# A change to a kernel

A Trainium2 kernel in raw Bass. Each change is traced through the code before it is run; then its result is given, and at the end why.

## The inputs

From the reference program:

~~~python
D_MODEL = 1024
BATCH = 1
SEQ = 512
DEPTH = 1
DEC_BATCH = 8
DEC_SEQ = 4
PAST_LEN = 4096
PAGE_SIZE = 128
HEAD_DIM = 64
NSA_HEADS = 8
NSA_KV_GROUPS = 2
NSA_REP = NSA_HEADS // NSA_KV_GROUPS
NSA_N_BRANCH = 3
CMP_BLOCK = 32
CMP_STRIDE = 16
CMP_SPAN = CMP_BLOCK // CMP_STRIDE
CMP_HIDDEN = 128
SEL_BLOCK = 64
N_SEL = 16
NSA_WINDOW = 512
BLOCKS_PER_PAGE = PAGE_SIZE // SEL_BLOCK
DIL_CONFIGS = ((128, 1), (512, 4), (2048, 16))
N_DIL_GROUPS = 3
DIL_HEADS = 8
SGU_CHUNK = 128
SGU_GROUPS = 8
SGU_WIDTH = SGU_GROUPS * HEAD_DIM
D_FF = 4 * D_MODEL
N_BRANCHES = 3
NSA_Q_W = NSA_HEADS * HEAD_DIM
NSA_KV_W = NSA_KV_GROUPS * HEAD_DIM
DIL_W = DIL_HEADS * HEAD_DIM
COL_SPLITS = (NSA_Q_W, 2 * NSA_N_BRANCH * NSA_KV_W, NSA_N_BRANCH * NSA_HEADS, 3 * N_DIL_GROUPS * DIL_W, 2 * SGU_WIDTH, N_BRANCHES * D_MODEL)
D_IN = sum(COL_SPLITS)
SPLIT_POINTS = tuple(int(c) for c in np.cumsum(COL_SPLITS)[:-1])
BLOCK_Q = 128
SEL_Q_BLOCK = 32
FORCED_SCORE = 1e4
RMS_EPS = 1e-6
~~~

The reference program's inputs, by name, type and shape:

~~~text
x_prompt: float32 [1, 512, 1024]
x_sample: float32 [8, 4, 1024]
cache_cmp_kv: float32 [320, 1, 128, 2, 2, 64]
cache_sel_kv: float32 [320, 1, 128, 2, 2, 64]
cache_win_kv: float32 [8, 1, 512, 2, 2, 64]
cache_dil1_kv: float32 [8, 1, 128, 2, 8, 64]
cache_dil2_kv: float32 [8, 1, 512, 2, 8, 64]
cache_dil3_kv: float32 [8, 1, 2048, 2, 8, 64]
page_table: int32 [8, 32]
norm_mix_g: float32 [1, 1024]
w_in: float32 [1, 1024, 10008]
cmp_pe: float32 [1, 2, 32, 64]
cmp_w1: float32 [1, 2, 2048, 128]
cmp_b1: float32 [1, 2, 128]
cmp_w2: float32 [1, 2, 128, 64]
sgu_ln_g: float32 [1, 512]
sgu_ln_b: float32 [1, 512]
sgu_w: float32 [1, 8, 128, 128]
sgu_b: float32 [1, 8, 128]
w_branch_a: float32 [1, 512, 1024]
w_branch_b: float32 [1, 512, 1024]
w_branch_c: float32 [1, 512, 1024]
w_out: float32 [1, 1024, 1024]
norm_mlp_g: float32 [1, 1024]
w_up: float32 [1, 1024, 4096]
w_down: float32 [1, 4096, 1024]
norm_final_g: float32 [1024]
~~~

## The kernel

This version passes the check below. Parts that the changes do not touch are left out, as marked.

~~~python
from contextlib import ExitStack
import numpy as np
import concourse.bass as bass
from concourse import mybir
F32 = mybir.dt.float32
I32 = mybir.dt.int32
ALU = mybir.AluOpType
ACT = mybir.ActivationFunctionType
AX = mybir.AxisListType
P = 128
D = 1024
KD = D // P
SEQ = 512
B = 8
S = 4
NS = B * S
NT = SEQ + NS
HT = NT // 2
NI = SEQ // P
# ... lines 20 to 22 left out
DH = 64
G = 2
R = 4
SCALE = DH ** -0.5
# ... lines 27 to 30 left out
HID = 128
# ... lines 32 to 37 left out
GELU_C = 0.7978845608028654
GELU_A = 0.044715
RMS_EPS = 1e-6
LN_EPS = 1e-5
RING = 6
UNIT = KD * P
DILK = 128 + 512 + 512
WINS = (128, 512, 2048)
C_ID = 0
C_ONE = C_ID + P
C_EPS = C_ONE + P
# ... lines 49 to 56 left out
C_END = C_TRI + P
# ... lines 58 to 73 left out
    for at, d in ((C_MC, 1), (C_M4, 4), (C_M16, 16)):
# ... lines 75 to 85 left out
    at = np.arange(P)
# ... lines 87 to 111 left out
U_V = 0
# ... lines 113 to 133 left out
    at = 1304 + 4608
# ... lines 135 to 142 left out
    at = 1304 + 4608 + 1024
# ... lines 144 to 180 left out
class Chain:
    def __init__(self, eng, sem):
        self.eng, self.sem, self.n, self.base, self.per = eng, sem, 0, 0, 0
# ... lines 184 to 186 left out
    def link(self, ins):
        self.n += 1
        ins.then_inc(self.sem, 1)
        self.wait()
    def count(self, ins):
        self.n += 1
        ins.then_inc(self.sem, 1)
    def wait(self):
        at = self.base + self.n
        hold(self.eng, self.sem, at)
# ... lines 197 to 208 left out
def trunk(nc, t):
    ctx = ExitStack()
    with ctx:
        def sb(name, shape, stack=ctx, dt=F32):
            return stack.enter_context(nc.sbuf_tensor(name, shape, dt))
        def sem(name):
            return ctx.enter_context(nc.semaphore(name))
        banks = [ctx.enter_context(nc.psum_tensor(f"bank{i}", [P, 512], F32)) for i in range(8)]
        con = sb("con", [P, C_END])
        row = sb("row", [P, R_END])
        norm_g = sb("norm_g", [P, 3, KD])
        hT = sb("hT", [P, KD, NT])
        oaT = sb("oaT", [P, R, NT])
        obT = sb("obT", [P, 4, NT])
        ocT = sb("ocT", [P, 4, NT])
# ... lines 224 to 226 left out
        bgate = sb("bgate", [P, 2, 3])
        ident = con[:, C_ID:C_ID + P]
        ones = con[:, C_ONE:C_ONE + P]
        names = ("const_landed g_landed sq_ready ss_ready std_ready h_ready w_used "
                 "dve_chain act_chain bulk_done out_done store_done".split())
        sm = {n: sem(n) for n in names}
        x_landed = [sem(f"input_landed{k}") for k in range(KD)]
        w_landed = [sem(f"w_landed{i}") for i in range(RING)]
        MET[0] = sm["const_landed"]
        dve_chain = Chain(None, sm["dve_chain"])
        def ring_slot(wr, u):
            return wr[:, u % RING, :]
# ... lines 239 to 243 left out
        def bulk_copies(eng, n):
            for name, b in bulk[sent["n"]:sent["n"] + n]:
                src, dst = t["cache_" + name], t["new_" + name]
# ... lines 247 to 258 left out
        def load_units(sp, wr, u0, n):
            for u in range(u0, u0 + n):
                if u >= RING:
                    sp.wait_ge(sm["w_used"], u - RING + 1)
                sp.dma_start(ring_slot(wr, u), t["w"][u]).then_inc(w_landed[u % RING], 16)
        def unit_landed(eng, u, turn=0, per=0):
            hold(eng, w_landed[u % RING], turn * (per // RING * 16) + 16 * (u // RING + 1))
# ... lines 266 to 275 left out
        bias = sb("bias", [HID, 2], pc)
        xk = sb("xk", [P, KD * NT], pc)
        xT = xk[:, :].rearrange("p (k q) -> p k q", k=KD)
# ... lines 279 to 282 left out
        p1 = ExitStack()
        p12 = ExitStack()
        wr = sb("wring", [P, RING, UNIT], pR)
        PBUF = 3
# ... lines 287 to 290 left out
        att_d = sb("att_d", [P, PBUF, 3], pR)
        qaT = sb("qaT", [P, R, SEQ], p12)
# ... lines 293 to 298 stand in the diff
        gate_t = sb("gate_t", [24, NT], p1)
        uT = att[:, 0:4 * NT].rearrange("p (n q) -> p n q", n=4)
        vn = att[:, 4 * NT:4 * NT + (NI + 1) * 512].rearrange("p (i c) -> p i c", i=NI + 1)
        tmp = att[:, 5 * NT + 2560 - NT:5 * NT + 2560]
        tmp2 = att[:, 5 * NT + 2560:6 * NT + 2560]
        mean = sb("mean", [P, 1], p1)
        var = sb("var", [P, NI + 1], p1)
# ... lines 306 to 314 stand in the diff
        s_tr_read = sem("tr_read")
        s_gexp = sem("gate_tanh")
# ... lines 317 to 323 stand in the diff
        s_ln = sem("ln_centred")
        s_lnv = sem("ln_squares_summed")
        s_std = sem("ln_deviation")
# ... lines 327 to 360 stand in the diff
            for k in range(KD):
                pe.matmul(banks[n % 2][0:m, 0:HT], w[:, k * P:k * P + m], hT[:, k, 0:HT],
                          start=(k == 0), stop=(k == KD - 1))
            for k in range(KD):
# ... lines 365 to 370 stand in the diff
                sp.dma_start(con[:, 0:C_HEAD], t["con"][:, 0:C_HEAD]).then_inc(sm["const_landed"], 16)
# ... lines 372 to 378 stand in the diff
                             ).then_inc(s_sgl, 16)
                sp.dma_start(ln_gb[:, 1, :], t["ln_b"].to_broadcast([P, 512])
# ... lines 381 to 388 stand in the diff
                sp.dma_start(w2[:, :, :], t["w2"]).then_inc(s_cw, 16)
                sp.dma_start(pe_t[:, :, :], t["pe_t"]).then_inc(s_cw, 16)
                sp.dma_start(b1[:, :], t["b1"]).then_inc(s_cw, 16)
                sp.wait_ge(s_t_read, 14)
# ... lines 393 to 416 stand in the diff
                bulk_copies(pool, 5)
            @block.scalar
            def _(act):
                ch = Chain(act, sm["act_chain"])
                for k in range(KD):
# ... lines 422 to 445 stand in the diff
                        act.wait_ge(s_uo, n)
                    else:
                        act.wait_ge(s_lnv, NI + 1)
                    bP, bS = banks[n % 2], banks[2 + n % 2]
                    act.activation(uT[:, n, 0:HT], bP[:, 0:HT], ACT.Copy)
                    act.activation(uT[:, n, HT:NT], bS[:, 0:HT], ACT.Copy)
                    act.activation(tmp[:, 0:HT], bP[:, 0:HT], ACT.Square)
                    act.activation(tmp[:, HT:NT], bS[:, 0:HT], ACT.Square).then_inc(s_t_read, 1)
                    act.wait_ge(s_gel2, 6 + n)
                    act.activation(tmp2[:, :], tmp2[:, :], ACT.Tanh, scale=GELU_C).then_inc(s_gel3, 1)
                act.activation(var[:, :], var[:, :], ACT.Sqrt, scale=1.0 / 512,
                               bias=con[:, C_EPS + 1:C_EPS + 2]).then_inc(s_std, 1)
                for n in range(10):
                    act.wait_ge(sm["w_used"], n + 9)
                    dst = qaT[:, n, :] if n < 4 else kvT[:, n - 4, :]
                    act.activation(dst[:, 0:HT], banks[n % 2][:, 0:HT], ACT.Copy).then_inc(s_t_read, 1)
                act.wait_ge(sm["w_used"], 19)
                act.activation(gate_t[:, 0:HT], banks[0][0:24, 0:HT], ACT.Tanh, scale=0.5)
                act.activation(gate_t[:, HT:NT], banks[2][0:24, 0:HT], ACT.Tanh,
                               scale=0.5).then_inc(s_t_read, 1)
            @block.vector
# ... lines 467 to 477 stand in the diff
                    dve.tensor_tensor(tmp2[0:m, 0:w], tmp2[0:m, 0:w], x, ALU.mult).then_inc(s_gel2, 1)
# ... lines 479 to 488 stand in the diff
                    ch.link(dve.tensor_scalar(v, v, 0.5, None, ALU.mult))
                    ch.link(dve.tensor_reduce(mean[0:m, 0:1], v, AX.X, ALU.add))
                    ch.link(dve.tensor_scalar(mean[0:m, 0:1], mean[0:m, 0:1], 1.0 / 512, None,
                                              ALU.mult))
                    dve.tensor_scalar(v, v, mean[0:m, 0:1], None, ALU.subtract).then_inc(s_ln, 1)
                for n in range(4):
                    dve.wait_ge(s_t_read, 1 + n)
                    inner(uT[:, n, :], P, NT)
                    dve.wait_ge(s_gel3, NI + 2 + n)
                    outer(uT[:, n, :], P, NT).then_inc(s_uo, 1)
                def a_tile(n):
                    dve.wait_ge(sm["w_used"], n + 9)
                    dst = qaT[:, n, :] if n < 4 else kvT[:, n - 4, :]
                    dstS = qaS[:, n, :] if n < 4 else kvS[:, n - 4, :]
                    dve.tensor_copy(dst[:, HT:SEQ], banks[2 + n % 2][:, 0:SEQ - HT])
                    dve.tensor_copy(dstS, banks[2 + n % 2][:, SEQ - HT:HT]).then_inc(s_t_readS, 1)
                a_tile(0)
                dve.wait_ge(s_sgl, 16 * 9)
                dve.wait_ge(s_std, 1)
                ch.link(dve.reciprocal(var[:, :], var[:, :]))
                for i in range(NI + 1):
# ... lines 510 to 514 left out
                    dve.tensor_tensor(v, v, ln_gb[0:m, 1, :], ALU.add).then_inc(s_v_ready, 1)
                    if i == 2:
                        a_tile(1)
                ch.count(dve.tensor_scalar(pt[:, :], pt[:, :], 0, LAST_PAGE, ALU.max, ALU.min))
                for h in range(8):
                    dve.tensor_tensor(wsT[:, h, :], wsT[:, h, :], con[:, C_TRI:C_TRI + P], ALU.mult)
                    last = dve.tensor_tensor(ws4[:, h, :], ws4[:, h, :], row[0:NS, R_SGU:R_SGU + NS],
# ... lines 522 to 526 left out
                for j in range(2):
                    dve.tensor_copy(v_nat[:, j, :, :].rearrange("p i d -> p (i d)"),
                                    banks[6 + j][:, :]).then_inc(s_tr_read, 1)
# ... lines 530 to 568 stand in the diff
                    if n >= 6:
                        pe.wait_ge(s_t_readS, n - 5)
                    last = t_tile(pe, wr, U_U + n, n, m=24 if n == 14 else P)
                    last.then_inc(sm["w_used"], 1)
                pe.wait_ge(s_t_read, 14)
                pe.wait_ge(s_t_readS, 10)
                for j, kv in enumerate((3, 5)):
                    for i in range(NI):
                        last = pe.transpose(banks[6 + j][:, i * P:i * P + P],
                                            kvT[:, kv, i * P:i * P + P], ident)
                last.then_inc(s_tr_ready, 1)
# ... lines 580 to 608 stand in the diff
        s_bias = sem("cmp_bias_summed")
        s_bias2 = sem("cmp_bias_ready")
        s_cx = sem("cmp_rows_ready")
# ... lines 612 to 643 left out
        def hidden_act(act, nseg, hidT, sqT, kv, n0):
            hold(act, s_hid, n0 + kv + 1)
            act.activation(hidT[:, kv, :, 0:nseg],
                           banks[0][:, 0:G * nseg].rearrange("p (g s) -> p g s", g=G),
                           ACT.Identity, bias=bias[:, kv:kv + 1]).then_inc(s_c1, 1)
            hold(act, s_c2, n0 + kv + 1)
            act.activation(sqT[:, kv, :, 0:nseg - 1], hidT[:, kv, :, 0:nseg - 1],
                           ACT.Square).then_inc(s_c3, 1)
        def tanh_act(act, nseg, inT, kv, n0):
            hold(act, s_c4, n0 + kv + 1)
            act.activation(inT[:, kv, :, 0:nseg - 1], inT[:, kv, :, 0:nseg - 1], ACT.Tanh,
                           scale=GELU_C).then_inc(s_c5, 1)
        def join_dve(dve, nseg, hidT, kv, n0):
            hold(dve, s_c1, n0 + kv + 1)
            h = hidT[:, kv, :, 0:nseg - 1]
            dve.tensor_tensor(h, h, banks[1][:, 0:G * nseg].rearrange(
                "p (g s) -> p g s", g=G)[:, :, 1:nseg], ALU.add).then_inc(s_c2, 1)
# ... lines 661 to 772 left out
        def tanh_unit_act(act, b, kv):
            act.wait_ge(s_hi, 2 * b + kv + 1)
            act.activation(hsq[:, :, 0:NC_S], hsq[:, :, 0:NC_S], ACT.Tanh,
                           scale=GELU_C * GELU_A).then_inc(s_ht, 1)
# ... lines 777 to 794 left out
        def project_act(act, b):
# ... lines 796 to 798 left out
            act.activation(vc[0:P - 1, b, 1, :], banks[7][0:P - 1, 256 + P:512], ACT.Copy,
                           scale=0.5).then_inc(s_h2r, 1)
# ... lines 801 to 828 left out
        def flip_short_pe(pe, n):
            r, hh, r0, i, w = place(n)
            pe.wait_ge(s_ptc, 3 * n + 1)
            pe.transpose(banks[2][0:NC_P, 0:P], att_T[n % PBUF][:, 2 * w:2 * w + NC_P],
                         ident).then_inc(s_tp, 1)
# ... lines 834 to 847 left out
        def exps_act(act, n):
# ... lines 849 to 851 left out
            for k, (o, ww) in enumerate(((2 * w, NC_P), (0, w), (w, w))):
                last = act.activation(T[:, o:o + ww], T[:, o:o + ww], ACT.Exp, scale=SCALE,
                                      bias=att_m[:, n % PBUF, k:k + 1],
                                      accum_out=att_d[:, n % PBUF, k:k + 1])
            last.then_inc(s_exp, 1)
        def copies_long_act(act, n):
# ... lines 858 to 860 left out
            for k in range(2):
                act.wait_ge(s_tp, 3 * n + k + 1)
                act.activation(att_pT[n % 2][:, 512 * k:512 * k + w], banks[2 + k][:, 0:w],
                               ACT.Copy).then_inc(s_ptc, 1)
        def copy_short_act(act, n):
            act.wait_ge(s_tp, 3 * n + 3)
            act.activation(att_pT[n % 2][0:NC_P, 1024:1024 + P], banks[2][0:NC_P, 0:P],
                           ACT.Copy).then_inc(s_ptc, 1)
# ... lines 869 to 885 left out
        def norm_dve(dve, ch, n):
# ... lines 887 to 896 left out
            ch.count(dve.tensor_scalar(c, c, d[:, 0:1], None, ALU.mult))
            ch.count(dve.tensor_scalar(T[:, 0:w], T[:, 0:w], d[:, 1:2], None, ALU.mult))
            dve.tensor_scalar(T[:, w:2 * w], T[:, w:2 * w], d[:, 2:3], None,
                              ALU.mult).then_inc(s_prob, 1)
        def turn_out(act, r):
            act.wait_ge(s_pv, NBLK * r + NBLK)
            act.activation(oaT[:, r, 0:SEQ], banks[4][:, :], ACT.Copy).then_inc(s_att, 1)
        with nc.Block() as block:
            @block.sync
            def _(sp):
                for c in range(CHUNKS):
# ... lines 908 to 913 stand in the diff
                hidden_act(act, nsegp, hidp, sqp, 0, 0)
                chunk_act(act, 0)
# ... lines 916 to 920 left out
                act.activation(kcP[:, :], banks[0][:, 0:NC_P], ACT.Copy, scale=0.5)
                act.activation(vcP[:, :], banks[1][0:NC_P, 0:P], ACT.Copy, scale=0.5).then_inc(s_ckr, 1)
# ... lines 923 to 942 left out
            def _(dve):
                ch = dve_chain.on(dve)
                for kv in range(2):
                    for g in range(G):
                        for j2 in range(2):
                            src = kvT[g * DH:g * DH + DH, kv, :].rearrange(
# ... lines 949 to 954 left out
                dve.sem_inc(s_bias2, 1)
# ... lines 956 to 979 left out
            def _(pe):
# ... lines 981 to 1079 left out
        def half_act(act, products):
            for n in products:
# ... lines 1082 to 1097 left out
                act.activation(gst3[:, g % 2, HT * hf:HT * hf + HT], banks[6 + hf][:, 0:HT], ACT.Tanh,
                               scale=0.5).then_inc(s_ev[hf], 1)
# ... lines 1100 to 1198 left out
        def mask3_dve(dve, ch, b, groups):
            t, i, w, wc, first, nt = step_of(b)
            for g in groups:
# ... lines 1202 to 1204 left out
                for hh in range(2):
# ... lines 1206 to 1209 left out
                    ins = dve.tensor_tensor(head(b, hh)[:, at:at + n], banks[bank + hh][:, 0:n], m,
# ... lines 1211 to 1269 left out
            def _(pool):
                bulk_copies(pool, len(bulk) - sent["n"])
            @block.scalar
            def _(act):
                fill = Fill()
                for b in range(-4, STEPS):
                    fill.step(b)
                    half_act(act, fill.take(4))
                    if b >= 0:
                        if b % 4 == 0:
                            for k in range(5):
                                turn_act(act, b, k)
                                half_act(act, fill.take(1))
                        for k in range(flip_groups(b)):
                            flip3_act(act, b, k)
                            half_act(act, fill.take(2))
                        half_act(act, fill.take(2))
                        if b + 1 < STEPS:
                            exp3_act(act, b + 1)
                        values3_act(act, b)
                    elif b == -1:
                        half_act(act, fill.take(14))
                        exp3_act(act, 0)
                    half_act(act, fill.take())
# ... lines 1294 to 1323 left out
            def _(pe):
                fill = Fill()
                for b in range(-4, STEPS):
                    fill.step(b)
                    more = -1 <= b < STEPS - 1
                    if more:
                        scores_ab_pe(pe, b + 1)
                    half_pe(pe, fill.take(4))
                    if b >= 0:
                        if b % 4 == 0:
                            for k in range(5):
                                turn_pe(pe, b, k)
                                half_pe(pe, fill.take(1))
                        for k in range(flip_groups(b)):
                            flip3_pe(pe, b, k)
                            half_pe(pe, fill.take(2))
                            if k == 0 and more:
                                scores_c_pe(pe, b + 1)
                        half_pe(pe, fill.take(2))
                        values3_pe(pe, b)
                    elif b == -1:
                        scores_c_pe(pe, 0)
                        half_pe(pe, fill.take(14))
                    half_pe(pe, fill.take())
# ... lines 1348 to 1813 left out
            def _(sp):
                def load_new(gg):
                    for g in range(3):
                        w = WINS[g]
                        sp.dma_start(dvn[S * g:S * g + S, :, :],
                                     t[f"new_dil{g + 1}"][GB * gg:GB * gg + GB, w - S:w, 512:1024]
                                     .rearrange("b s n -> s b n")).then_inc(s_dn, 16)
                for n in range(NQ):
                    load_quad(sp, mybir.EngineType.SP, 0, n)
                for k in range(2):
                    sp.dma_start(vnew[S * k:S * k + S, :, :], t["scr_v"][:, k, :].rearrange(
                        "(b s) n -> s b n", s=S)).then_inc(s_vn, 16)
                load_new(0)
                for n in range(NQ, len(QUADS)):
                    load_quad(sp, mybir.EngineType.SP, 0, n)
                    if n == SECOND + NQ + 1:
                        sp.wait_ge(s_dvv, 10)
                        load_new(1)
            @block.gpsimd
            def _(pool):
                for n in range(len(QUADS)):
                    load_quad(pool, mybir.EngineType.Pool, 1, n)
# ... lines 1836 to 1954 left out
        th = sb("th", [P, 3, 4 * HT], p6)
# ... lines 1956 to 2025 left out
        def residual_dve(dve, x, p, p1, scale, s_done, base, made, kept, s_last):
            u2, u3 = u7[:, 0, :], u7[:, 1, :]
            def add(out, a):
                if scale == 1.0:
                    ins = dve.tensor_tensor(out, a, out, ALU.add)
                else:
                    ins = dve.scalar_tensor_tensor(out=out, in0=a, scalar=scale, in1=out,
# ... lines 2033 to 2092 left out
        with nc.Block() as block:
            @block.sync
            def _(sp):
                def load_gates(f):
                    for h in range(2):
                        sp.dma_start(gm[:, f % GM, h, :], t["scr_gates"][2 * f + h]
                                     ).then_inc(s_gl[f % GM], 16)
                for x in range(3):
                    load_stream(sp, x)
                for f in range(2):
                    load_gates(f)
                for x in range(3, 6):
                    load_stream(sp, x)
                for f in range(2, GM):
                    load_gates(f)
                for x in range(6, 26):
                    sp.wait_ge(s_bu, x - 5 if x < 18 else 12 + (x - 18) // 2 + 1)
                    load_stream(sp, x)
                    if x < 14:
                        sp.wait_ge(s_br, 4 * (x - 5) + 1)
                        load_gates(x - 2)
                    if x < 14 and x >= 6 + 0:
                        sp.dma_start(x6[:, x - 6, :], t["xT"][:, x - 6, :]).then_inc(s_x6, 16)
            @block.scalar
            def _(act):
                for f in range(4):
                    act.wait_ge(s_bm, 6 * f + 1)
                    if f:
                        act.wait_ge(s_bs, 11 * (f - 1) + 3)
                    act.activation(u7[:, 4, :], prod_bank(f, 1), ACT.Copy).then_inc(s_bk, 1)
                    if f < 3:
                        act.wait_ge(s_bs, 11 * f + 11)
                        squares_act(act, f, 0)
            @block.vector
            def _(dve):
# ... lines 2128 to 2137 left out
                for f in range(12):
                    jp, i = f // 3, f % 3
                    dve.wait_ge(s_gl[f % GM], 16 + 32 * (f // GM + 1))
                    for q, (h, b) in enumerate(((0, 0), (1, 0), (0, 1), (1, 1))):
# ... lines 2142 to 2148 left out
                        if i:
                            dve.wait_ge(s_br, 4 * f + q + 1)
                            ins = dve.tensor_tensor(m, m, g, ALU.add)
# ... lines 2152 to 2221 left out
        rstd = th[:, 0, 0:NT]
# ... lines 2223 to 2273 left out
        with nc.Block() as block:
            @block.sync
            def _(sp):
                for v in range(3, 32):
                    sp.wait_ge(s_u7, v - 2)
                    for x in range(U7 + 2 * v, U7 + 2 * v + 2):
                        load_stream(sp, x)
                for hf in range(2):
                    for m in range(2 if hf == 0 else 4):
                        n = 4 if hf == 0 else 2
                        sp.wait_ge(sm["h_ready"], 3 * KD + KD * hf + n * m + n)
                        sp.dma_start(t["yT"][:, n * m:n * m + n, HT * hf:HT * hf + HT],
                                     hT[:, n * m:n * m + n, HT * hf:HT * hf + HT]
                                     ).then_inc(sm["out_done"], 16)
            @block.scalar
            def _(act):
                def root(n, hf, bank):
                    act.wait_ge(sm["ss_ready"], 2 * n + hf)
                    act.activation(rstd[:, HT * hf:HT * hf + HT], bank[:, 0:HT], ACT.Sqrt,
                                   scale=1.0 / D, bias=con[:, C_EPS:C_EPS + 1]
                                   ).then_inc(sm["std_ready"], 1)
                for hf in range(2):
                    root(1, hf, banks[4 + hf])
                for n, at in enumerate(FIRST):
                    act.wait_ge(s_pr, n + 1) if n < 3 else act.wait_ge(s_u7, 1)
                    act.activation(u7[:, at, :], first_bank(at), ACT.Relu).then_inc(s_ar, 1)
                for i in range(1, 16):
                    act.wait_ge(s_pr, up_made(i, 1))
                    if i > 1:
                        act.wait_ge(s_rd, up_read(i - 1, 2))
                    act.activation(u7[:, 4, :], prod_bank7(i, 1), ACT.Copy).then_inc(s_ar, 1)
                for jp in range(4):
                    act.wait_ge(s_dp, DP + 6 * jp + 1)
                    if jp == 0:
                        act.wait_ge(s_rd, up_read(15, 2))
                    act.activation(u7[:, 4, :], prod_bank7(16 + jp, 1), ACT.Copy).then_inc(s_ar, 1)
                    act.wait_ge(s_dr, DR + 11 * jp + 11)
                    if jp < 3:
                        squares_act(act, jp, 1)
                for hf in range(2):
                    root(2, hf, banks[hf])
            @block.vector
            def _(dve):
# ... lines 2317 to 2371 left out
                for i in range(1, 16):
                    g, k = i // 4, i % 4
                    p = {n: prod_bank7(i, n) for n in ORDER}
                    u2, u3, c1, c2, p1 = (u7[:, n, :] for n in range(5))
# ... lines 2376 to 2429 left out
            def _(pe):
                pair_landed(pe, 0)
                for hf in range(2):
                    for k in range(KD):
                        pe.wait_ge(sm["h_ready"], KD + KD * hf + k + 1)
# ... lines 2435 to 2494 left out
        with nc.Block() as block:
            @block.sync
            def _(sp):
                sp.wait_ge(sm["out_done"], 48 + 16 * 6)
                sp.wait_ge(sm["store_done"], 256)
                sp.wait_ge(sm["bulk_done"], 16 * sent["n"])
_OUTS = [("yT", (P, KD, NT)), ("kvT", (P, 6, SEQ)), ("kvS", (P, 6, NS)), ("dilT", (4, P, 6, SEQ)),
         ("new_win", (B, 512, 256)), ("new_dil1", (B, 128, 1024)), ("new_dil2", (B, 512, 1024)),
         ("new_dil3", (B, 2048, 1024)), ("sgu_v", (NS, 512))]
# ... lines 2504 to 2510 stand in the diff
       ("dil_k12", (B, 4, 2, P, 512)), ("dil_v", (B, P, 9, 512)),
       ("cache_win", (B, 512, 256)), ("cache_dil1", (B, 128, 1024)), ("cache_dil2", (B, 512, 1024)),
       ("cache_dil3", (B, 2048, 1024))]
DEBUG = []
def kernel(x_prompt, x_sample, cache_cmp_kv, cache_sel_kv, cache_win_kv, cache_dil1_kv,
# ... lines 2516 to 2521 left out
    x = np.concatenate([f(x_prompt)[0], f(x_sample).reshape(NS, D)], 0)
    con, row = shape_constants()
    a = {
        "xT": x.reshape(NT, KD, P).transpose(2, 1, 0),
        "con": con, "row": row,
        "norm_g": np.stack([f(norm_mix_g)[0], f(norm_mlp_g)[0], f(norm_final_g)]
# ... lines 2528 to 2530 left out
        "ln_g": f(sgu_ln_g), "ln_b": f(sgu_ln_b),
        "wsT": f(sgu_w)[0].transpose(2, 0, 1),
# ... lines 2533 to 2539 stand in the diff
        "b1": f(cmp_b1)[0].T,
        **sample_caches(f(cache_cmp_kv)[:, 0], f(cache_sel_kv)[:, 0], f(cache_win_kv)[:, 0],
# ... lines 2542 to 2579 left out
~~~

## The check

Each version is built for the chip and then run in the instruction-level simulator with its race detector on. The run must end, and the outputs must be finite and agree with the reference within bounds. A version can fail by a data race, a semaphore race, a deadlock, NaN or inf, wrong values, a read of memory that it has not written, or a refusal by the build. The simulator fills memory that was never written with NaN and refuses most reads of bytes that still belong to an earlier tile.

## Change 1, to the kernel above

~~~diff
--- before.py
+++ after.py
@@ -293,6 +293,8 @@
         kvT = sb("kvT", [P, 6, SEQ], p12)
         v_nat = sb("v_nat", [P, 2, NI, P], p12)
         gate_n = sb("gate_n", [P, NI, 24], p12)
+        newn = sb("newn", [NS, 4, P], p12)
+        gate_s = sb("gate_s", [NS, 24], p12)
         def sq(k):
             return oaT[:, k, :] if k < 4 else obT[:, k - 4, :]
         rstd = sb("rstd", [P, NT], p1)
@@ -306,9 +308,8 @@
         ln_gb = sb("ln_gb", [P, 2, 512], p1)
         wsT = sb("wsT", [P, 8, P], p1)
         ws4 = sb("ws4", [NS, 8, NS], p1)
-        bs = sb("bs", [2, 4, P + NS], p1)
-        half = sb("half", [2, P], p1)
-        newn = sb("newn", [NS, 4, P], p1)
+        bs = sb("bs", [P, 4, P + NS], p1)
+        rcol = sb("rcol", [P, NI + 1], p1)
         s_t_read = sem("t_read")
         s_t_readS = sem("t_readS")
         s_tr_ready = sem("tr_ready")
@@ -317,7 +318,10 @@
         s_gate = sem("gate_ready")
         s_uo = sem("u_ready")
         s_vz = sem("v_bank_ready")
-        s_vz_read = sem("v_bank_read")
+        s_vz_read = sem("v_rows_scaled")
+        s_gel0 = sem("v_rows_squared")
+        s_xg = sem("input_weighted")
+        s_rr = sem("deviations_turned")
         s_gel1 = sem("gelu_square")
         s_gel2 = sem("gelu_inner")
         s_gel3 = sem("gelu_tanh")
@@ -327,34 +331,28 @@
         s_v_ready = sem("v_ready")
         s_ws = sem("spatial_weights_ready")
         s_mix = sem("mixed_ready")
-        s_mix_read = sem("mixed_read")
         s_rows = sem("gate_rows_landed")
         s_scr = sem("scratch_written")
         s_sgl = sem("sgu_landed")
         s_cw = sem("cmp_weights_landed")
         s_stat = sem("rows_written")
-        def rms_act(act, ch, src, sqb, n, rstd, squares=True):
-            for k in range(KD if squares else 0):
-                act.activation(sqb(k), src[:, k, :], ACT.Square).then_inc(sm["sq_ready"], 1)
-            act.wait_ge(sm["ss_ready"], n + 1)
+        def squares_pe(pe, k):
+            pe.wait_ge(sm["sq_ready"], k + 1)
             for hf in range(2):
-                last = act.activation(rstd[:, HT * hf:HT * hf + HT], banks[hf][:, 0:HT], ACT.Sqrt,
-                                      scale=1.0 / D, bias=con[:, C_EPS:C_EPS + 1])
-            last.then_inc(sm["std_ready"], 1)
-        def rms_pe(pe, sqb, n):
-            for k in range(KD):
-                pe.wait_ge(sm["sq_ready"], KD * n + k + 1)
-                for hf in range(2):
-                    last = pe.matmul(banks[hf][:, 0:HT], ones, sqb(k)[:, HT * hf:HT * hf + HT],
-                                     start=(k == 0), stop=(k == KD - 1))
-            last.then_inc(sm["ss_ready"], 1)
-        def rms_dve(dve, ch, src, dst, n, rstd):
-            dve.wait_ge(sm["std_ready"], n + 1)
-            ch.link(dve.reciprocal(rstd[:, :], rstd[:, :]))
-            for k in range(KD):
-                dve.scalar_tensor_tensor(out=dst[:, k, :], in0=src[:, k, :],
-                                         scalar=norm_g[:, n, k:k + 1], in1=rstd[:, :],
-                                         op0=ALU.mult, op1=ALU.mult).then_inc(sm["h_ready"], 1)
+                last = pe.matmul(banks[hf][:, 0:HT], ones, sq(k)[:, HT * hf:HT * hf + HT],
+                                 start=(k == 0), stop=(k == KD - 1))
+            if k == KD - 1:
+                last.then_inc(sm["ss_ready"], 1)
+        ROWS = (NI,) + tuple(range(NI))
+        def rows_of(i):
+            return P if i < NI else NS
+        def v_bank(i):
+            return banks[4 + i] if i < NI else banks[3]
+        def v_product(pe, i, k):
+            m = rows_of(i)
+            return pe.matmul(v_bank(i)[0:m, :], xT[:, k, i * P:i * P + m],
+                             ring_slot(wr, U_V + k // 2)[:, (k % 2) * 512:(k % 2) * 512 + 512],
+                             start=(k == 0), stop=(k == KD - 1))
         def t_tile(pe, wr, u, n, turn=0, per=0, m=P):
             unit_landed(pe, u, turn, per)
             w = ring_slot(wr, u)
@@ -365,6 +363,8 @@
                 last = pe.matmul(banks[2 + n % 2][0:m, 0:HT], w[:, k * P:k * P + m],
                                  hT[:, k, HT:NT], start=(k == 0), stop=(k == KD - 1))
             return last
+        def mix_bank(n):
+            return banks[(1, 4, 5, 0)[n]]
         with nc.Block() as block:
             @block.sync
             def _(sp):
@@ -372,7 +372,9 @@
                 sp.dma_start(norm_g[:, :, :], t["norm_g"]).then_inc(sm["const_landed"], 16)
                 for k in range(KD):
                     sp.dma_start(xT[:, k, :], t["xT"][:, k, :]).then_inc(x_landed[k], 16)
-                load_units(sp, wr, 0, RING)
+                    if k in (0, 3):
+                        load_units(sp, wr, k // 3, 1)
+                load_units(sp, wr, 2, RING - 2)
                 sp.dma_start(con[:, C_HEAD:], t["con"][:, C_HEAD:]).then_inc(s_sgl, 16)
                 sp.dma_start(row[:, :], t["row"]).then_inc(s_sgl, 16)
                 sp.dma_start(ln_gb[:, 0, :], t["ln_g"].to_broadcast([P, 512])
@@ -381,8 +383,9 @@
                              ).then_inc(s_sgl, 16)
                 sp.dma_start(wsT[:, :, :], t["wsT"]).then_inc(s_sgl, 16)
                 sp.dma_start(ws4[:, :, :], t["ws4"]).then_inc(s_sgl, 16)
-                sp.dma_start(bs[:, :, :], t["bs"]).then_inc(s_sgl, 16)
-                sp.dma_start(half[:, :], t["half"]).then_inc(s_sgl, 16)
+                for hh in range(2):
+                    sp.dma_start(bs[hh * DH:hh * DH + DH, :, :],
+                                 t["bs"][hh:hh + 1].to_broadcast([DH, 4, P + NS])).then_inc(s_sgl, 16)
                 sp.dma_start(pt[:, :], t["page_table"]).then_inc(s_sgl, 16)
                 load_units(sp, wr, RING, U_DIL - RING)
                 sp.dma_start(w1[:, :, :, :], t["w1"]).then_inc(s_cw, 16)
@@ -393,24 +396,17 @@
                 sp.wait_ge(s_t_readS, 10)
                 sp.dma_start(t["kvT"], kvT[:, :, :]).then_inc(sm["out_done"], 16)
                 sp.dma_start(t["kvS"], kvS[:, :, :]).then_inc(sm["out_done"], 16)
-                sp.wait_ge(s_gate, 1)
-                for i in range(24):
-                    g, r, c = i // 12, i // 3 % 4, i % 3
-                    sp.dma_start(t["scr_gate"][:, g, :, r:r + 1, c].rearrange("b s o -> o b s"),
-                                 gate_t[i:i + 1, SEQ:NT].rearrange("o (b s) -> o b s", s=S),
-                                 allow_slow_non_contiguous=True).then_inc(s_scr, 16)
-                sp.wait_ge(s_tr_read, 3)
+                sp.wait_ge(s_v_ready, NI + 1)
+                sp.dma_start(t["sgu_v"], vn[0:NS, NI, :]).then_inc(sm["out_done"], 16)
+                sp.wait_ge(s_tr_read, 4)
+                for g in range(G):
+                    sp.dma_start(t["scr_gate"][:, g].rearrange("b s r c -> b s (r c)"),
+                                 gate_s[:, 12 * g:12 * g + 12]).then_inc(s_scr, 16)
                 sp.dma_start(t["scr_v"], newn[:, 0:2, :]).then_inc(s_scr, 16)
                 for i in range(2):
                     for b in range(B):
                         sp.dma_start(t["new_win"][b, 512 - S:512, P * i:P * i + P],
                                      newn[S * b:S * b + S, 2 + i, :]).then_inc(sm["store_done"], 16)
-                sp.wait_ge(s_scr, 16 * 25)
-                sp.dma_start(bgate[:, :, :], t["scr_gate"].rearrange(
-                    "(t j) g s r c -> (j g s r) t c", t=2)).then_inc(s_rows, 16)
-                sp.wait_ge(s_v_ready, NI + 1)
-                sp.dma_start(t["sgu_v"], vn[0:NS, NI, :]).then_inc(sm["out_done"], 16)
-                sp.wait_ge(s_rows, 16)
             @block.gpsimd
             def _(pool):
                 pool.wait_ge(s_sgl, 16 * 9)
@@ -422,24 +418,23 @@
                     act.wait_ge(x_landed[k], 16)
                     act.activation(sq(k), xT[:, k, :], ACT.Square).then_inc(sm["sq_ready"], 1)
                 act.wait_ge(sm["const_landed"], 32)
-                rms_act(act, ch, xT, sq, 0, rstd, squares=False)
-                for i in range(NI + 1):
-                    m = P if i < NI else NS
-                    if i < NI:
-                        act.wait_ge(s_vz, i + 1)
-                    else:
-                        act.wait_ge(sm["w_used"], 4)
+                act.wait_ge(sm["ss_ready"], 1)
+                for hf in range(2):
+                    last = act.activation(rstd[:, HT * hf:HT * hf + HT], banks[hf][:, 0:HT], ACT.Sqrt,
+                                          scale=1.0 / D, bias=con[:, C_EPS:C_EPS + 1])
+                last.then_inc(sm["std_ready"], 1)
+                for i, at in enumerate(ROWS):
+                    m = rows_of(at)
+                    act.wait_ge(s_vz_read, i + 1)
                     if i:
                         act.wait_ge(s_lnv, i)
-                    act.activation(vn[0:m, i, :], banks[4 + i % 2][0:m, :], ACT.Copy)
-                    act.activation(tmp[0:m, 0:512], banks[4 + i % 2][0:m, :],
-                                   ACT.Square).then_inc(s_vz_read, 1)
+                    act.activation(tmp[0:m, 0:512], vn[0:m, at, :], ACT.Square).then_inc(s_gel0, 1)
                     act.wait_ge(s_gel2, i + 1)
                     act.activation(tmp2[0:m, 0:512], tmp2[0:m, 0:512], ACT.Tanh,
                                    scale=GELU_C).then_inc(s_gel3, 1)
                     act.wait_ge(s_ln, i + 1)
-                    act.activation(tmp[0:m, 0:512], vn[0:m, i, :], ACT.Square,
-                                   accum_out=var[0:m, i:i + 1]).then_inc(s_lnv, 1)
+                    act.activation(tmp[0:m, 0:512], vn[0:m, at, :], ACT.Square,
+                                   accum_out=var[0:m, at:at + 1]).then_inc(s_lnv, 1)
                 for n in range(4):
                     act.wait_ge(sm["w_used"], 5 + n)
                     if n:
@@ -467,11 +462,24 @@
             def _(dve):
                 ch = dve_chain.on(dve)
                 dve.wait_ge(sm["const_landed"], 32)
+                ch.count(dve.memset(var[:, :], 1.0))
                 for k in range(KD):
-                    dve.wait_ge(x_landed[k], 16)
-                last = dve.memset(var[:, :], 1.0)
-                ch.count(last)
-                rms_dve(dve, ch, xT, hT, 0, rstd)
+                    dve.wait_ge(sm["sq_ready"], k + 1)
+                    dve.tensor_scalar(xT[:, k, :], xT[:, k, :], norm_g[:, 0, k:k + 1], None,
+                                      ALU.mult).then_inc(s_xg, 1)
+                dve.wait_ge(sm["std_ready"], 1)
+                ch.link(dve.reciprocal(rstd[:, :], rstd[:, :]))
+                dve.sem_inc(sm["std_ready"], 1)
+                dve.wait_ge(s_xg, KD)
+                def normed(k):
+                    dve.tensor_tensor(hT[:, k, :], xT[:, k, :], rstd[:, :], ALU.mult).then_inc(
+                        sm["h_ready"], 1)
+                for k in range(4):
+                    normed(k)
+                dve.wait_ge(s_rr, 1)
+                turned = banks[2][:, 0:32 * NI + 32].rearrange("p (i c) -> p i c", c=32)
+                ch.count(dve.tensor_copy(rcol[:, 0:NI], turned[:, 0:NI, 0]))
+                ch.link(dve.tensor_copy(rcol[0:NS, NI:NI + 1], turned[0:NS, NI, 0:1]))
                 def inner(x, m, w):
                     ch.link(dve.tensor_scalar(tmp2[0:m, 0:w], tmp[0:m, 0:w], GELU_A, 1.0, ALU.mult,
                                               ALU.add))
@@ -479,10 +487,17 @@
                 def outer(x, m, w):
                     return dve.scalar_tensor_tensor(out=x, in0=tmp2[0:m, 0:w], scalar=1.0, in1=x,
                                                     op0=ALU.add, op1=ALU.mult)
-                for i in range(NI + 1):
-                    m = P if i < NI else NS
-                    v = vn[0:m, i, :]
+                for i, at in enumerate(ROWS):
+                    m = rows_of(at)
+                    v = vn[0:m, at, :]
+                    dve.wait_ge(s_vz, i + 1)
+                    dve.tensor_scalar(v, v_bank(at)[0:m, :], rcol[0:m, at:at + 1], None,
+                                      ALU.mult).then_inc(s_vz_read, 1)
+                    if i == 0:
+                        for k in range(4, KD):
+                            normed(k)
                     dve.wait_ge(s_vz_read, i + 1)
+                    dve.wait_ge(s_gel0, i + 1)
                     inner(v, m, 512)
                     dve.wait_ge(s_gel3, 1 + i)
                     ch.link(outer(v, m, 512))
@@ -530,39 +545,65 @@
                 dve.wait_ge(s_t_read, 15)
                 dve.tensor_scalar(gate_t[:, :], gate_t[:, :], 0.5, 0.5, ALU.mult,
                                   ALU.add).then_inc(s_gate, 1)
+                def mixed(n):
+                    x = (tmp, tmp2)[n % 2][:, 0:512]
+                    dve.wait_ge(s_mix, n + 1)
+                    ch.link(dve.tensor_tensor(
+                        x.rearrange("p (c q) -> p c q", c=NI),
+                        mix_bank(n)[:, :].rearrange("p (c q) -> p c q", c=NI),
+                        bs[:, n, 0:P].unsqueeze(1).to_broadcast([P, NI, P]), ALU.add))
+                    ch.count(dve.scalar_tensor_tensor(out=ocT[:, n, 0:SEQ], in0=x, scalar=0.5,
+                                                      in1=uT[:, n, 0:SEQ], op0=ALU.mult, op1=ALU.mult))
+                for n in range(3):
+                    mixed(n)
                 dve.wait_ge(s_tr_ready, 2)
                 dve.tensor_copy(newn[:, :, :].rearrange("p i d -> p (i d)"),
                                 banks[6][0:NS, :]).then_inc(s_tr_read, 1)
-                dve.tensor_copy(gate_n[:, :, :], banks[7][:, 0:NI * 24].rearrange(
-                    "p (i c) -> p i c", i=NI)).then_inc(s_tr_read, 1)
-                for n in range(4):
-                    dve.wait_ge(s_mix, n + 1)
-                    dve.scalar_tensor_tensor(out=ocT[:, n, 0:SEQ], in0=banks[(n + 1) % 2][:, :],
-                                             scalar=0.5, in1=uT[:, n, 0:SEQ], op0=ALU.mult,
-                                             op1=ALU.mult)
-                    dve.scalar_tensor_tensor(out=ocT[:, n, SEQ:NT], in0=banks[2 + (n + 1) % 2][:, 0:NS],
-                                             scalar=0.5, in1=uT[:, n, SEQ:NT], op0=ALU.mult,
-                                             op1=ALU.mult).then_inc(s_mix_read, 1)
+                ch.count(dve.tensor_copy(gate_n[:, :, :], banks[7][:, 0:NI * 24].rearrange(
+                    "p (i c) -> p i c", i=NI)))
+                dve.tensor_copy(gate_s[:, :], banks[7][0:NS, NI * 24:NI * 24 + 24]
+                                ).then_inc(s_tr_read, 1)
+                mixed(3)
+                ch.wait()
+                x = tmp[:, 0:4 * NS].rearrange("p (n q) -> p n q", n=4)
+                ch.link(dve.tensor_tensor(x, banks[3][:, 0:4 * NS].rearrange("p (n q) -> p n q", n=4),
+                                          bs[:, :, P:P + NS], ALU.add))
+                ch.link(dve.scalar_tensor_tensor(out=ocT[:, :, SEQ:NT], in0=x, scalar=0.5,
+                                                 in1=uT[:, :, SEQ:NT], op0=ALU.mult, op1=ALU.mult))
             @block.tensor
             def _(pe):
                 pe.wait_ge(sm["const_landed"], 32)
-                rms_pe(pe, sq, 0)
+                for k in range(4):
+                    if k % 2 == 0:
+                        unit_landed(pe, U_V + k // 2)
+                    pe.wait_ge(s_xg, k + 1)
+                    for i in ROWS:
+                        last = v_product(pe, i, k)
+                    if k % 2:
+                        last.then_inc(sm["w_used"], 1)
+                    if k < 2:
+                        for j in range(4 * k, 4 * k + 4):
+                            squares_pe(pe, j)
+                pe.wait_ge(s_xg, KD)
+                for i in ROWS:
+                    for k in range(4, KD):
+                        if i == ROWS[0] and k % 2 == 0:
+                            unit_landed(pe, U_V + k // 2)
+                        last = v_product(pe, i, k)
+                        if i == ROWS[-1] and k == 5:
+                            last.then_inc(sm["w_used"], 1)
+                    last.then_inc(s_vz, 1)
+                    if i == ROWS[0]:
+                        pe.wait_ge(sm["std_ready"], 2)
+                        for j in range(NI + 1):
+                            m = rows_of(j)
+                            last = pe.transpose(banks[2][0:m, 32 * j:32 * j + 32],
+                                                rstd[0:32, j * P:j * P + m], ident[0:32, 0:32])
+                        last.then_inc(s_rr, 1)
+                pe.wait_ge(s_vz, NI + 1)
+                pe.sem_inc(sm["w_used"], 1)
                 pe.wait_ge(sm["h_ready"], KD)
-                for i in range(NI + 1):
-                    m = P if i < NI else NS
-                    if i >= 2:
-                        pe.wait_ge(s_vz_read, i - 1)
-                    for k in range(KD):
-                        if i == 0 and k % 2 == 0:
-                            unit_landed(pe, U_V + k // 2)
-                        w = ring_slot(wr, U_V + k // 2)
-                        last = pe.matmul(banks[4 + i % 2][0:m, :], hT[:, k, i * P:i * P + m],
-                                         w[:, (k % 2) * 512:(k % 2) * 512 + 512],
-                                         start=(k == 0), stop=(k == KD - 1))
-                        if i == NI and k % 2:
-                            last.then_inc(sm["w_used"], 1)
-                    if i < NI:
-                        last.then_inc(s_vz, 1)
+                pe.wait_ge(s_vz_read, 1)
                 for n in range(15):
                     if n >= 2:
                         pe.wait_ge(s_t_read, n - 1)
@@ -580,29 +621,26 @@
                 pe.wait_ge(s_ws, 1)
                 pe.wait_ge(s_v_ready, NI + 1)
                 for n in range(4):
-                    if n >= 2:
-                        pe.wait_ge(s_mix_read, n - 1)
-                    elif n == 1:
+                    if n == 3:
                         pe.wait_ge(s_t_read, 15)
                         pe.wait_ge(s_tr_read, 2)
                         for j, kv in enumerate((3, 5, 4, 5)):
                             pe.transpose(banks[6][0:NS, j * P:j * P + P], kvS[:, kv, :], ident)
                         pe.wait_ge(s_gate, 1)
-                        for i in range(NI):
-                            last = pe.transpose(banks[7][:, i * 24:i * 24 + 24],
-                                                gate_t[:, i * P:i * P + P], ident[0:24, 0:24])
+                        for i in range(NI + 1):
+                            m = rows_of(i)
+                            last = pe.transpose(banks[7][0:m, i * 24:i * 24 + 24],
+                                                gate_t[:, i * P:i * P + m], ident[0:24, 0:24])
                         last.then_inc(s_tr_ready, 1)
-                    bP, bS = banks[(n + 1) % 2], banks[2 + (n + 1) % 2]
                     for c in range(NI + 1):
-                        m = P if c < NI else NS
-                        dst = bP[:, c * P:c * P + P] if c < NI else bS[:, 0:NS]
-                        bb = bs[:, n, 0:P] if c < NI else bs[:, n, P:P + NS]
-                        pe.matmul(dst, half[:, :], bb, start=True, stop=False)
+                        m = rows_of(c)
                         for hh in range(2):
                             h = 2 * n + hh
+                            r = slice(hh * DH, hh * DH + DH)
+                            dst = mix_bank(n)[r, c * P:c * P + P] if c < NI \
+                                else banks[3][r, n * NS:n * NS + NS]
                             w = wsT[:, h, :] if c < NI else ws4[:, h, :]
-                            last = pe.matmul(dst[hh * DH:hh * DH + DH, :],
-                                             vn[0:m, c, h * DH:h * DH + DH], w, start=False,
+                            last = pe.matmul(dst, vn[0:m, c, h * DH:h * DH + DH], w, start=True,
                                              stop=True)
                     last.then_inc(s_mix, 1)
         p1.close()
@@ -908,6 +946,12 @@
                     load_chunk(sp, c)
                 sp.wait_ge(s_x, CHUNKS)
                 load_units(sp, wr, U_DIL, RING)
+            @block.gpsimd
+            def _(pool):
+                pool.wait_ge(s_scr, 48)
+                pool.dma_start(bgate[:, :, :], t["scr_gate"].rearrange(
+                    "(t j) g s r c -> (j g s r) t c", t=2)).then_inc(s_rows, 16)
+                pool.wait_ge(s_rows, 16)
             @block.scalar
             def _(act):
                 act.sem_inc(s_att, 1)
@@ -2504,7 +2548,7 @@
 _SCRATCH = [("scr_gates", (24, P, NT)), ("scr_gate", (B, G, S, R, 3)), ("scr_v", (NS, 2, P))]
 _IN = [("xT", (P, KD, NT)), ("con", (P, C_END)), ("row", (P, R_END)), ("norm_g", (P, 3, KD)),
        ("w", (N_UNITS, P, UNIT)), ("ln_g", (1, 512)), ("ln_b", (1, 512)), ("wsT", (P, 8, P)),
-       ("ws4", (NS, 8, NS)), ("bs", (2, 4, P + NS)), ("half", (2, P)),
+       ("ws4", (NS, 8, NS)), ("bs", (2, 4, P + NS)),
        ("w1", (P, 2, 16, HID)), ("w2", (HID, 2, DH)), ("pe_t", (P, 2, 16)), ("b1", (HID, 2)),
        ("page_table", (1, B * PAGES)), ("cmp_pages", (320, P, 256)), ("sel_pages", (320, P, 256)),
        ("win_k", (B, P, 512)), ("win_v", (B, P, 4, P)), ("dil_k0", (B, P, 512)),
@@ -2533,7 +2577,6 @@
         "ws4": np.tile(f(sgu_w)[0, :, :S, :S].transpose(2, 0, 1), (B, 1, B)),
         "bs": np.concatenate([f(sgu_b)[0], np.tile(f(sgu_b)[0, :, :S], (1, B))], 1
                              ).reshape(4, 2, P + NS).transpose(1, 0, 2),
-        "half": np.repeat(np.eye(2, dtype=np.float32), DH, 1),
         "w1": f(cmp_w1)[0].reshape(2, 16, P, HID).transpose(2, 0, 1, 3),
         "w2": f(cmp_w2)[0].transpose(1, 0, 2),
         "pe_t": f(cmp_pe)[0].reshape(2, 16, P).transpose(2, 0, 1),
~~~

### Trace

1. The diff, in order.
- Allocations: `newn` moves to p12, `gate_s` is new, `bs` becomes [P,4,160], `half` goes, `rcol` is new.
- Semaphores: `s_gel0`, `s_xg` and `s_rr` are new; `s_mix_read` goes.
- `rms_act/pe/dve` give way to `squares_pe`, `ROWS`, `v_bank` (banks 4-7, samples in 3) and `v_product`.
- `mix_bank` is banks 1,4,5,0.
- SP: units 0 and 1 load among the x tiles; `bs` takes two broadcast DMAs; gate rows go out in two DMAs; `bgate` moves to Pool in the next block.
- ACT: Square reads `vn`, not PSUM.
- DVE: weights `xT` in place, adds `sem_inc` on `std_ready`, turns `rstd` into `rcol`, scales V rows, and gains `mixed`.
- PE: V product from weighted `xT`, transposes of `rstd`, sample gates into bank 7, mixing without bias matmuls.
- Host: `half` is dropped.

2. Space. `bs` keeps 640 elements, or 2560 bytes per partition. `half` frees 512, `rcol` takes 20 and `gate_s` 96. `newn` keeps its 2048 bytes but lives longer. Growth in p12 is about 2.1 KiB; the total cannot be formed from the printed lines.

3. Does weighting `xT` in place overtake its readers? ACT's Square of tile k raises `sq_ready` to k+1; DVE waits for k+1 before writing that tile and raises `s_xg`. PE waits `s_xg` k+1 before `v_product`, and `s_xg` 8 before k=4..7. Tiles 0, 3 and 7 are all covered. `norm_g` is covered by `const_landed` 32.

4. V accumulation. At k=0 each of banks 3,4,5,6,7 gets `start=True`; the groups sit in different banks, so no start clears another group's bits. Squares go to banks 0 and 1. `s_vz` rises 1..5 in `ROWS` order 4,0,1,2,3, and DVE takes them in that order.

5. `w_used`. The passing code raised it 4 times for V. Now k=1 and k=3 give 2, k=5 on the last row gives 3, and `pe.sem_inc` after `s_vz` 5 gives 4. Ring waits and `5+n` keep their meaning.

6. Turning `rstd`. PE waits `std_ready` 2, then transposes `rstd[0:32, 128j:...]` into bank 2 at 32j, out to column 160. DVE waits `s_rr` 1 and copies column 0 of each group, then links. Tile n=0 later writes banks 0 and 2; PE first waits `s_vz_read` 1, which follows that link on DVE. Tile 1 writes bank 3, and the same `s_vz_read` 1 says bank 3 was read.

7. LayerNorm loop. i=0 (at=4): DVE scales into `vn[0:32,4]`, `s_vz_read` 1; ACT squares into `tmp`, `s_gel0` 1; DVE waits for both. i=2: ACT waits `s_lnv` 2 before rewriting `tmp`. i=4: `s_lnv` ends at 5. `var` is indexed by `at`, so all five columns are filled. The memset of `var` was issued ahead of all this, and the chain link waits have covered it.

8. Mixing banks. Before mix n=0, PE holds `s_t_read` 14 and `s_t_readS` 10: tile 13's reads of banks 1 and 3 are done. Banks 4 and 5 were read before `a_tile(0)`. Bank 0 (n=3) waits `s_t_read` 15. Each output range gets one `start=True` matmul with no later accumulation, so cleared bits lose nothing. DVE reads bank 3 only after `s_mix` 4.

9. Does `mixed` reuse `tmp` safely? mixed(2) rewrites `tmp`; the link inside mixed(1) waited for mixed(0)'s last read. mixed(3) rewrites `tmp2` after mixed(2)'s link. `ch.wait()` precedes the sample part. `s_sgl` still counts 9 DMAs: con, row, ln_g, ln_b, wsT, ws4, two for bs, pt.

10. Scratch. `s_tr_read` reaches 2+1+1 = 4. `s_scr` is 16*3 = 48, matching Pool's wait. Gate column 12g+3r+c matches (r c). The readers of `bgate` are in left-out lines. PE's n=3 branch waits `s_gate`, which DVE raises before mixed(0), so no cycle forms.

11. Now the shared semaphore `std_ready`, which outlives the block. In the passing code `last.then_inc(sm["std_ready"], 1)` is the block's only increment: it ends at 1. Here ACT gives 1, then `dve.sem_inc(sm["std_ready"], 1)` gives 2. Is it used cumulatively later? `root` increments it for (1,0), (1,1), (2,0), (2,1). Its companion wait `2 * n + hf` on `ss_ready` starts from a block-1 total of 1, and `h_ready` is waited at `3 * KD + KD * hf + ...`; both run through the kernel without a reset.

12. Values of `std_ready`. Before: 1, then roots give 2,3,4,5. After: 2, then 3,4,5,6. No later hunk adjusts a wait. The DVE waits are left out, but in the passing version none can exceed 5, and one that protects root(1,0) has to ask for 2. That value now stands before root(1,0) has run. Even a wait of 5, the largest possible for root(2,1), is now met by root(2,0).

13. Effect. `rstd = th[:, 0, 0:NT]` is written by ACT's Sqrt half by half and then read by DVE for the reciprocal. With the wait one short, nothing holds DVE behind that Sqrt; both touch the same half of `rstd`. ACT and DVE are separate streams ordered only by semaphores. The increments themselves remain ordered, so this is an unordered access to memory, not competing increments.

14. Is `ss_ready` shifted too? `squares_pe` increments it once, at k=7; it stays at 1. `h_ready` gets 8 from `normed`. Only `std_ready` is shifted.

15. Weighing. The first block's new ordering holds up at each place traced. The extra `std_ready` increment leaves every later wait on it one early, on every schedule. The exact DVE lines are unseen, but the counts bound them. The forecast is a data race on `rstd` between ACT's Sqrt and DVE in the final stages. Smaller risks are the 3-D to 2-D gate DMA and a hidden early reader of `bgate`.

Verdict before the run: it fails with a data race (chance of passing: 22 in 100).

### Result

The version failed with a data race.

~~~text
RaceCondition: Single-core race (core 0)
READ(th) without proper synchronization with prior op WRITE(th) which is Activation instruction #693, but this READ is only synchronized with Activation instructions through #692.
Prior Instruction I-16123 : ACT Activation wait:S[ss_ready]>=2 out=[dt.float32@th_set:[[3264, 128], [1, 272]]] in=[dt.float32@bank4_set:[[512, 128], [1, 272]], dt.float32@con_set+256:[[2434, 128], [1, 1]], 0.0009765625, 0] func=ActivationFunctionType.Sqrt  update:S[std_ready]++1
Current Instruction I-16212 : DVE Reciprocal wait:S[std_ready]>=2 out=[dt.float32@th_set:[[3264, 128], [1, 272]]] in=[dt.float32@th_set:[[3264, 128], [1, 272]]]  update:S[dve_chain]++1
~~~

## Trying a fix

Steps 11 to 13 found this fault. `dve.sem_inc(sm["std_ready"], 1)` already supplies the 2 that DVE Reciprocal I-16212 waits for, so it reads `th` unordered with ACT Sqrt #693 (I-16123); only #692 is covered. PE's signal must leave `std_ready` at 1; `h_ready` already provides one.

~~~diff
--- before.py
+++ after.py
@@ -470,5 +470,4 @@
                 dve.wait_ge(sm["std_ready"], 1)
                 ch.link(dve.reciprocal(rstd[:, :], rstd[:, :]))
-                dve.sem_inc(sm["std_ready"], 1)
                 dve.wait_ge(s_xg, KD)
                 def normed(k):
@@ -595,5 +594,5 @@
                     last.then_inc(s_vz, 1)
                     if i == ROWS[0]:
-                        pe.wait_ge(sm["std_ready"], 2)
+                        pe.wait_ge(sm["h_ready"], 1)
                         for j in range(NI + 1):
                             m = rows_of(j)
~~~

`std_ready` leaves the first block at 1 again, so the later wait for 2 needs root(1,0). `normed(0)` raises `h_ready` only after the reciprocal's link, which keeps PE's transposes behind the finished `rstd`. DVE runs it before waiting for `s_rr`, so no cycle forms. `h_ready` still totals 8, and no space or semaphore is added. The remaining risk is a second fault hidden by the stop. Chance of passing: 88 in 100.

The patched version passed the check.

The pass confirms the forecast on the check; the patched version was not run on a chip. It cures the fault and keeps the rest of the change, but PE's transposes of `rstd` no longer overlap `normed(0)`. In the cause, "must leave `std_ready` at 1" is too strong: raising every later wait on it by one would also do. No other printed increment of a shared semaphore needs mending.

## Why change 1 failed

A wait for at least a count orders its engine behind a write only if the count cannot be reached without that write. Before the change the first block ended at 1, so `root(1, 0, ...)` alone could raise `std_ready` to 2. The Trainium skill's architecture overview says engines run in parallel and synchronize only through semaphores, so on a chip DVE could invert old bytes of `th` and give wrong outputs (not run).

The trace in hindsight. The forecast was right. Steps 11 and 12 decided it, and both hold: the block's total goes from 1 to 2, and a wait for 2 is then met before root(1,0) has run. Step 12's "has to ask for 2" gives the least count: a larger one would also protect root(1,0). Recounted: `s_sgl` has 9 DMAs; `s_scr` is 48; `s_tr_read` is 4; `w_used` gains 4. Steps 12 and 13 inferred the DVE wait and the reciprocal from left-out lines; the message prints the reciprocal and its wait, for 2. The other later DVE waits on `std_ready` are not printed. Step 10 left the readers of `bgate` open, and step 2 left the space total open. The patched version passed with both unchanged, which settles them for the check.

To carry over. When a change adds an increment to a semaphore whose count is not reset, compare the new totals with the threshold of each wait on it, in later blocks too. Where the semaphore's increments are all equal, an added increment that is ordered neither after a wait nor after the increments which that wait counted lets the wait pass one event early, unless its threshold is raised.
